# LRU output scaling moved from the Pool engine to ScalarE, the LRU square sum moved to accumulating matmuls, and the VectorE work around output pairs 0 to 2 reordered

A Trainium2 kernel in raw Bass, reviewed for correctness before it was run.

## The reference

~~~python
import jax, jax.numpy as jnp
from jax import lax
import numpy as np
D_MODEL = 2048
BATCH = 1
SEQ = 256
DEPTH = 1
CHUNK = 64
EPS = 1e-6
D_LRU = 1024
LRU_BLOCKS = 16
LRU_BLOCK = D_LRU // LRU_BLOCKS
CONV_W = 4
LRU_C = 8.0
N_HEADS = 16
N_KV = 4
Q_PER_KV = N_HEADS // N_KV
HEAD_DIM = 64
D_ATTN = N_HEADS * HEAD_DIM
D_KV = N_KV * HEAD_DIM
WINDOW = 128
WIN_CHUNKS = WINDOW // CHUNK
ROT_DIM = HEAD_DIM // 4
ROPE_THETA = 500000.0
D_IN = 2 * D_LRU + D_ATTN + 2 * D_KV
D_MIX = D_LRU + D_ATTN
N_GROUPS = 4
EXPERTS_PER_GROUP = 8
N_EXPERTS = N_GROUPS * EXPERTS_PER_GROUP
TOP_K = 2
D_EXPERT = 512
D_PLE = 256
kernel_name = "hymba_rglru_swa_hiermoe_block"
F32 = jnp.float32
NEG = -1e30
def rmsnorm(x, g):
    xf = x.astype(F32)
    y = xf * lax.rsqrt(jnp.mean(xf * xf, axis=-1, keepdims=True) + EPS) * g.astype(F32)
    return y.astype(x.dtype)
def causal_conv(x, w, b):
    c = x.shape[-1]
    y = lax.conv_general_dilated(x, w.reshape(CONV_W, 1, c).astype(x.dtype), window_strides=(1,),
                                 padding=[(CONV_W - 1, 0)], dimension_numbers=('NWC', 'WIO', 'NWC'),
                                 feature_group_count=c)
    return y + b.astype(x.dtype)
def rg_lru(xc, w_a, b_a, w_i, b_i, lam):
    bsz, s, _ = xc.shape
    xb = xc.reshape(bsz, s, LRU_BLOCKS, LRU_BLOCK)
    r = jax.nn.sigmoid(jnp.einsum('bshi,hij->bshj', xb, w_a).reshape(bsz, s, D_LRU).astype(F32) + b_a.astype(F32))
    i = jax.nn.sigmoid(jnp.einsum('bshi,hij->bshj', xb, w_i).reshape(bsz, s, D_LRU).astype(F32) + b_i.astype(F32))
    log_a = -LRU_C * r * jax.nn.softplus(-lam.astype(F32))
    a = jnp.exp(log_a)
    u = jnp.sqrt(-jnp.expm1(2.0 * log_a)) * (i * xc.astype(F32))
    def combine(left, right):
        a1, b1 = left
        a2, b2 = right
        return a1 * a2, a2 * b1 + b2
    _, h = lax.associative_scan(combine, (a, u), axis=1)
    return h.astype(xc.dtype)
def partial_rope(x, positions):
    half = ROT_DIM // 2
    inv_freq = ROPE_THETA ** (-jnp.arange(0, ROT_DIM, 2, dtype=F32) / ROT_DIM)
    ang = positions.astype(F32)[..., None] * inv_freq
    cos = jnp.cos(ang)[:, :, None, :].astype(x.dtype)
    sin = jnp.sin(ang)[:, :, None, :].astype(x.dtype)
    x1, x2, rest = x[..., :half], x[..., half:ROT_DIM], x[..., ROT_DIM:]
    return jnp.concatenate([x1 * cos - x2 * sin, x2 * cos + x1 * sin, rest], axis=-1)
def shift_chunks(t, j):
    if j == 0:
        return t
    pad = jnp.zeros_like(t[:, :j])
    return jnp.concatenate([pad, t[:, :-j]], axis=1)
def swa_sink_attention(q, k, v, sinks):
    bsz, s = q.shape[0], q.shape[1]
    nc = s // CHUNK
    qc = q.reshape(bsz, nc, CHUNK, N_KV, Q_PER_KV, HEAD_DIM)
    kc = k.reshape(bsz, nc, CHUNK, N_KV, HEAD_DIM)
    vc = v.reshape(bsz, nc, CHUNK, N_KV, HEAD_DIM)
    offs = list(range(WIN_CHUNKS - 1, -1, -1))
    kk = jnp.concatenate([shift_chunks(kc, j) for j in offs], axis=2)
    vv = jnp.concatenate([shift_chunks(vc, j) for j in offs], axis=2)
    key_off = jnp.repeat(jnp.array(offs, dtype=jnp.int32), CHUNK)
    valid = (jnp.arange(nc, dtype=jnp.int32)[:, None] - key_off[None, :]) >= 0
    valid = valid[None, :, None, None, None, :]
    scores = jnp.einsum('bnqhgd,bnkhd->bnhgqk', qc, kk).astype(F32) * (HEAD_DIM ** -0.5)
    scores = jnp.where(valid, scores, NEG)
    sink = jnp.broadcast_to(sinks.astype(F32).reshape(1, 1, N_KV, Q_PER_KV, 1, 1), scores.shape[:-1] + (1,))
    probs = jax.nn.softmax(jnp.concatenate([scores, sink], axis=-1), axis=-1)[..., :-1]
    out = jnp.einsum('bnhgqk,bnkhd->bnqhgd', probs.astype(v.dtype), vv)
    return out.reshape(bsz, s, D_ATTN)
def hier_moe(xn, w_rg, b_rg, w_re, b_re, w1, w3, w2):
    bsz, s, d = xn.shape
    t = xn.reshape(bsz * s, d)
    n = t.shape[0]
    g_probs = jax.nn.softmax((t @ w_rg).astype(F32) + b_rg.astype(F32), axis=-1)
    g_w, g_idx = lax.top_k(g_probs, 1)
    e_logits = ((t @ w_re).astype(F32) + b_re.astype(F32)).reshape(n, N_GROUPS, EXPERTS_PER_GROUP)
    e_logits = jnp.take_along_axis(e_logits, g_idx[:, :, None], axis=1)[:, 0]
    e_top, e_idx = lax.top_k(e_logits, TOP_K)
    weights = g_w * jax.nn.softmax(e_top, axis=-1)
    expert_id = g_idx * EXPERTS_PER_GROUP + e_idx
    combine = jnp.sum(jax.nn.one_hot(expert_id, N_EXPERTS, dtype=F32) * weights[..., None], axis=1)
    out = jnp.zeros((n, d), F32)
    for e in range(N_EXPERTS):
        hdn = jax.nn.silu(t @ w1[e]) * (t @ w3[e])
        out = out + combine[:, e:e + 1] * (hdn @ w2[e]).astype(F32)
    return out.reshape(bsz, s, d).astype(xn.dtype)
def setup_inputs(seed: int = 0) -> dict:
    key = jax.random.key(seed)
    ks = iter(jax.random.split(key, 40))
    nrm = lambda shape, scale: jax.random.normal(next(ks), shape, F32) * scale
    gain = lambda shape: 1.0 + 0.02 * jax.random.normal(next(ks), shape, F32)
    a0 = jax.random.uniform(next(ks), (DEPTH, D_LRU), F32, 0.9, 0.999)
    return {
        "x": nrm((BATCH, SEQ, D_MODEL), 1.0),
        "p": nrm((DEPTH, BATCH, SEQ, D_PLE), 1.0),
        "positions": jnp.broadcast_to(jnp.arange(SEQ, dtype=jnp.int32), (BATCH, SEQ)),
        "g_mix": gain((DEPTH, D_MODEL)),
        "w_in": nrm((DEPTH, D_MODEL, D_IN), D_MODEL ** -0.5),
        "conv_w": nrm((DEPTH, CONV_W, D_LRU), CONV_W ** -0.5),
        "conv_b": nrm((DEPTH, D_LRU), 0.01),
        "w_a": nrm((DEPTH, LRU_BLOCKS, LRU_BLOCK, LRU_BLOCK), LRU_BLOCK ** -0.5),
        "b_a": nrm((DEPTH, D_LRU), 0.01),
        "w_i": nrm((DEPTH, LRU_BLOCKS, LRU_BLOCK, LRU_BLOCK), LRU_BLOCK ** -0.5),
        "b_i": nrm((DEPTH, D_LRU), 0.01),
        "lam": jnp.log(a0) - jnp.log1p(-a0),
        "g_q": gain((DEPTH, HEAD_DIM)),
        "g_k": gain((DEPTH, HEAD_DIM)),
        "sinks": nrm((DEPTH, N_HEADS), 0.5),
        "g_out_lru": gain((DEPTH, D_LRU)),
        "g_out_attn": gain((DEPTH, D_ATTN)),
        "w_out": nrm((DEPTH, D_MIX, D_MODEL), D_MIX ** -0.5),
        "g_moe": gain((DEPTH, D_MODEL)),
        "w_rg": nrm((DEPTH, D_MODEL, N_GROUPS), D_MODEL ** -0.5),
        "b_rg": nrm((DEPTH, N_GROUPS), 0.01),
        "w_re": nrm((DEPTH, D_MODEL, N_EXPERTS), D_MODEL ** -0.5),
        "b_re": nrm((DEPTH, N_EXPERTS), 0.01),
        "w1": nrm((DEPTH, N_EXPERTS, D_MODEL, D_EXPERT), D_MODEL ** -0.5),
        "w3": nrm((DEPTH, N_EXPERTS, D_MODEL, D_EXPERT), D_MODEL ** -0.5),
        "w2": nrm((DEPTH, N_EXPERTS, D_EXPERT, D_MODEL), D_EXPERT ** -0.5),
        "w_ple": nrm((DEPTH, D_PLE, D_MODEL), D_PLE ** -0.5),
        "g_ple": gain((DEPTH, D_MODEL)),
        "g_pg": gain((DEPTH, D_MODEL)),
        "w_pg": nrm((DEPTH, D_MODEL, D_MODEL), D_MODEL ** -0.5),
        "b_pg": nrm((DEPTH, D_MODEL), 0.01),
    }
def reference(x, p, positions, g_mix, w_in, conv_w, conv_b, w_a, b_a, w_i, b_i, lam, g_q, g_k, sinks,
              g_out_lru, g_out_attn, w_out, g_moe, w_rg, b_rg, w_re, b_re, w1, w3, w2,
              w_ple, g_ple, g_pg, w_pg, b_pg):
    bsz, s, _ = x.shape
    h = x
    splits = [D_LRU, 2 * D_LRU, 2 * D_LRU + D_ATTN, 2 * D_LRU + D_ATTN + D_KV]
    for i in range(DEPTH):
        xn = rmsnorm(h, g_mix[i])
        z = xn @ w_in[i]
        x_lru, gate_lru, q, k, v = jnp.split(z, splits, axis=-1)
        xc = causal_conv(x_lru, conv_w[i], conv_b[i])
        y_lru = rg_lru(xc, w_a[i], b_a[i], w_i[i], b_i[i], lam[i]) * jax.nn.gelu(gate_lru)
        q = partial_rope(rmsnorm(q.reshape(bsz, s, N_HEADS, HEAD_DIM), g_q[i]), positions)
        k = partial_rope(rmsnorm(k.reshape(bsz, s, N_KV, HEAD_DIM), g_k[i]), positions)
        v = v.reshape(bsz, s, N_KV, HEAD_DIM)
        y_attn = swa_sink_attention(q, k, v, sinks[i])
        y = jnp.concatenate([rmsnorm(y_lru, g_out_lru[i]), rmsnorm(y_attn, g_out_attn[i])], axis=-1)
        h = h + y @ w_out[i]
        h = h + hier_moe(rmsnorm(h, g_moe[i]), w_rg[i], b_rg[i], w_re[i], b_re[i], w1[i], w3[i], w2[i])
        pe = rmsnorm(p[i] @ w_ple[i], g_ple[i])
        gate = jax.nn.sigmoid((rmsnorm(h, g_pg[i]) @ w_pg[i]).astype(F32) + b_pg[i].astype(F32))
        h = h + (gate * pe.astype(F32)).astype(h.dtype)
    return h
_drawn_inputs = setup_inputs
def setup_inputs(seed=0):
    import zlib
    import numpy as np
    out = dict(_drawn_inputs(seed))
    spreads = {}
    factors = {'b_a': 29.883,
     'b_i': 8.0,
     'g_k': 2.997,
     'sinks': 42.88,
     'g_out_lru': 12.336,
     'g_out_attn': 11.025,
     'b_rg': 26.94,
     'b_re': 42.716,
     'g_ple': 138.18,
     'g_pg': 67.175,
     'b_pg': 136.864,
     'g_moe': 6.461}
    for name, (base, spread) in spreads.items():
        noise = np.random.default_rng([zlib.crc32(name.encode()), seed]).standard_normal(out[name].shape)
        drawn = base * np.exp(spread * noise) if base else spread * noise
        out[name] = __import__('jax').numpy.asarray(drawn.astype(out[name].dtype))
    for name, factor in factors.items():
        out[name] = (out[name] * factor).astype(out[name].dtype)
    return out
~~~

## The kernel before

This version passed the check below.

Parts that the change does not touch are left out, as marked.

~~~python
import math
from contextlib import ExitStack
import numpy as np
import concourse.bass as bass
from concourse import mybir
P = 128
ALU = mybir.AluOpType
ACT = mybir.ActivationFunctionType
F32 = mybir.dt.float32
I32 = mybir.dt.int32
AX = mybir.AxisListType.X
T, D = 256, 2048
NT = T // P
KD = D // P
CHUNK = 64
EPS = 1e-6
D_LRU, CB = 1024, 8
CONV_W = 4
HEADS, KV, HD = 16, 4, 64
QK = HEADS + KV
ROT = HD // 4
HALF = ROT // 2
THETA = 500000.0
GROUPS, PER_GROUP = 4, 8
NE = GROUPS * PER_GROUP
D_EXP = 512
D_PLE = 256
NEG = -1e30
FAR = 1000
NL = GROUPS + NE
RING = 12
CH = 2048
WIN_GROUPS = (4, 5, 6, 0, 1, 2, 3)
WIN_CHUNKS = 4 * len(WIN_GROUPS)
BLOCKS_FROM = 4 * 3
LRU_GROUPS = 4
IN_SLOTS = (0, 1, 2, 3, 4, 5, 10, 11, 8, 9, 6, 7)
LRU_ORDER = (0, 1, 3, 4, 5, 2, 6)
S_COPIES = 2
WOUT_B = WIN_CHUNKS
WOUT_A = WIN_CHUNKS + 8
FRONT_CHUNKS = WIN_CHUNKS + 16
EXPERT_CHUNKS = 12
ROUND_CHUNKS = NE * EXPERT_CHUNKS
QUAD = 4
QUADS = NE // QUAD
SLOTS = P // QUAD
GATHERS = 4 * (QUADS + 1)
SELECTS = QUADS + 1
ROUNDS = T // SLOTS
OPEN_QUADS = 4
FULL_QUADS = QUADS - OPEN_QUADS
FULL = FULL_QUADS * QUAD
OPEN = NE - FULL
W13_CHUNKS = 8
PIECES = 4
QUAD_PAIRS = 2 * W13_CHUNKS + 2
QUAD_CHUNKS = 2 * QUAD_PAIRS
OPEN_CHUNKS = OPEN_QUADS * QUAD_CHUNKS
assert 2 * QUAD_PAIRS % RING == 0
EARLY_GATHERS = 4 * (FULL_QUADS + 1)
EARLY_SELECTS = FULL_QUADS + 1
LATE_PLACES = 3
PLACES = RING + LATE_PLACES
# ... lines 65 to 69 left out
ROUND_MAGIC = 1.5 * 2 ** 23
PI_BELOW = 3.1415925
LOADS = EXPERT_CHUNKS // 2
AHEAD = 8
AHEAD_PAIRS = 3
AWAKE = 4
PLE_STEP = {3: 0, 4: 1, 5: 2}
USED = (3, 4, 7, 8, 10, 12)
PAIRS = RING // 2
PRODUCTS = 7
IN_STEPS = 14
OUT_STEPS = 7
PAIRS_OF_OUT = 4
IN_BANKS = (4, 5, 6, 7, 2, 3, 4)
MADE_IN = 8
WHOLE_BY = {(0, 0): 4, (1, 1): 5, (0, 1): 6, (1, 0): 7}
LAST_WHOLE_BY = {(0, 2): 4, (0, 3): 5, (1, 3): 6, (1, 2): 7}
TURNS = ((0, 0), (0, 1), (1, 0), (1, 1), (0, 2), (0, 3), (1, 3), (1, 2))
SQUARES = ((0, 0), (1, 1), (0, 1), (1, 0), (0, 2), (0, 3), (1, 3), (1, 2))
SUM_BANKS = (2, 3)
TAIL_BANK, SIDE_BANK = 0, 1
ROOT_BANK = 7
LOGIT_BANKS = (2, 1)
# ... lines 93 to 127 left out
OUT_UNITS = out_units()
# ... lines 129 to 154 left out
PLACED = place_pieces()
def build(nc, x, p, positions, g_mix, w_in, conv_w, conv_b, w_a, b_a, w_i, b_i, lam, g_q, g_k, sinks,
          g_out_lru, g_out_attn, w_out, g_moe, w_rg, b_rg, w_re, b_re, w1, w3, w2,
          w_ple, g_ple, g_pg, w_pg, b_pg, out):
    with ExitStack() as ctx:
        def sb(name, shape, dt=F32):
            return ctx.enter_context(nc.sbuf_tensor(name, shape, dt))
        def sem(name):
            return ctx.enter_context(nc.semaphore(name))
# ... lines 164 to 189 left out
        def part(lo, n, *dims):
# ... lines 191 to 196 left out
                return v.rearrange("p (a b c d) -> p a b c d", a=dims[0], b=dims[1], c=dims[2])
            return v
        xl = part(0, CB * (T + 3), CB, T + 3)
        xl_flat = part(0, CB * T, CB, T)
        xc = part(2072, CB * T, CB, T)
        t1 = part(4120, CB * T, CB, T)
        t2 = part(6168, CB * T, CB, T)
        gt = part(8216, CB * T, CB, T)
        qkv = part(10264, NT * (QK + KV) * HD, NT, QK + KV, HD)
        qk, v = qkv[:, :, 0:QK, :], qkv[:, :, QK:QK + KV, :]
        yat = part(10264, NT * HEADS * HD, NT, HEADS, HD)
        vs = part(13336, NT * KV * HD, NT, KV, HD)
        kT = part(13848, KV * T, KV, T)
        sqk = [part(4120, QK * HD, QK, HD), part(6168, QK * HD, QK, HD)]
        junkB = part(4120, 2048, 2, 1024)
        ysum = part(2072, T)
        rope = part(13848, 4 * QK * HALF, 4, QK, HALF)
        prm = part(13848, P)
        gm_rows = part(14592, P)
        ones_row = part(14720, P)
        warm = part(14848, 2)
        angles = part(14000, 6 * NT * HALF, 6, NT, HALF)
        hs_flat = hs[:, :, :, :].rearrange("p t k m -> p (t k m)")
        hT_flat = hT[:, :, :].rearrange("p k t -> p (k t)")
        h_flat = h[:, :, :].rearrange("p t d -> p (t d)")
        hs_t = hs[:, :, :, :].rearrange("p t k m -> p t (k m)")
        bd = hs_flat[:, 0:2048].rearrange("p (w c j) -> p w c j", w=2, c=CB)
        S = [part(4120, HEADS * P, HEADS, P), part(6168, HEADS * P, HEADS, P)]
        qT = hs_flat[:, 2048:4096].rearrange("p (j t) -> p j t", j=CB)
        PT = hs_flat[:, 2048:4096].rearrange("p (h q) -> p h q", h=HEADS)
        yT = hs_flat[:, 2048:4096].rearrange("p (c t) -> p c t", c=CB)
        XG = part(0, 2 * KD * P, 2, KD, P)
        YG = part(8192, 512)
        H13 = part(8704, D_EXP, 4, P)
        SL = part(9216, 4 * SLOTS, 4, SLOTS)
        HDN = part(9344, 4 * SLOTS, 4, SLOTS)
        SEL = part(9472, NT * P, NT, P)
        SELW = part(9728, NT * P, NT, P)
        G = part(9984, NT * P, NT, P)
# ... lines 236 to 260 left out
        ps = ctx.enter_context(nc.psum_tensor("ps", [P, 8, 512], F32))
# ... lines 262 to 265 left out
        wr_loaded, ple_loaded = sem("wr_loaded"), sem("ple_loaded")
        wr_ready = sem("wr_ready")
        loaded = [sem(f"loaded{s}") for s in range(RING)]
        w_ple_loaded = sem("w_ple_loaded")
        ahead_loaded = [sem(f"ahead_loaded{a}") for a in range(AHEAD_PAIRS)]
        open_loaded = [sem(f"open_loaded{s}") for s in range(PLACES)]
        chunks_used, open_used = sem("chunks_used"), sem("open_used")
        consts_ready = sem("consts_ready")
        pool_step, dve_step, act_step = sem("pool_step"), sem("dve_step"), sem("act_step")
        prm_ps, prm_ready = sem("prm_ps"), sem("prm_ready")
        ss_ready, ms_ready, rstd_ready = sem("ss_ready"), sem("ms_ready"), sem("rstd_ready")
        hs_act, hs_dve, hT_ps, hT_act, hT_dve = sem("hs_act"), sem("hs_dve"), sem("hT_ps"), sem("hT_act"), sem("hT_dve")
        qkv_ready, block_ps, block_copied = sem("qkv_ready"), sem("block_ps"), sem("block_copied")
        zeroed, xc_ready = sem("zeroed"), sem("xc_ready")
        gates_ps, gates_ready, lru_act = sem("gates_ps"), sem("gates_ready"), sem("lru_act")
        lru_dve, made_pool = sem("lru_dve"), sem("made_pool")
        lam_act, lam_sum = sem("lam_act"), sem("lam_sum")
        qsq_ready, qms_ready, qr_ready, qk_ready = (
            sem("qsq_ready"), sem("qms_ready"), sem("qr_ready"), sem("qk_ready"))
        qT_ps, qT_ready, kT_ps, kT_ready = sem("qT_ps"), sem("qT_ready"), sem("kT_ps"), sem("kT_ready")
        scores_ps, S_ready, shifted, exp_ready = (
            sem("scores_ps"), sem("S_ready"), sem("shifted"), sem("exp_ready"))
        PT_ps, PT_act, PT_dve, pv_ps, yat_ready = sem("PT_ps"), sem("PT_act"), sem("PT_dve"), sem("pv_ps"), sem("yat_ready")
        yT_ps, yT_act, yT_dve = sem("yT_ps"), sem("yT_act"), sem("yT_dve")
        ssA_ps, ssB_ready, msBA_ready, rBA_ready = sem("ssA_ps"), sem("ssB_ready"), sem("msBA_ready"), sem("rBA_ready")
        pieces_added, ss1_ready, products_ps = sem("pieces_added"), sem("ss1_ready"), sem("products_ps")
        made_dve = sem("made_dve")
        xnT_ps, xnT_act, xnT_dve = sem("xnT_ps"), sem("xnT_act"), sem("xnT_dve")
        sums_made, lasts_made = sem("sums_made"), sem("lasts_made")
        slots_moved = sem("slots_moved")
        logits_ps, route_shifted, route_exp = sem("logits_ps"), sem("route_shifted"), sem("route_exp")
# ... lines 297 to 328 left out
        X_BANKS = ((4, 5), (6, 7), (0, 1), (4, 5))
        XN_BANKS = (4, 5, 6, 7)
# ... lines 331 to 368 left out
        def w_last(engine, j):
            c = pair_chunk(j) + 1
            engine.wait_ge(loaded[c % RING], landed(c))
            engine.wait_ge(products_ps, PRODUCTS * (j + 1 + LRU_GROUPS) + 4)
            return w_block(j, 1, 0)
        block = ctx.enter_context(nc.Block())
        @block.sync
        def _(sp_q):
# ... lines 377 to 379 left out
            for g, cols in enumerate(WIN_GROUPS):
                lru = g - 3
                if lru == 0:
                    sp_q.wait_ge(made_dve, 7)
                    sp_q.wait_ge(products_ps, 3)
                elif lru > 0:
                    sp_q.wait_ge(products_ps, PRODUCTS * lru)
                    if lru > 1:
                        sp_q.wait_ge(block_ps, lru - 1)
# ... lines 389 to 393 left out
            for c in range(16):
                part_, n, cq = c // 8, c // 2 % 4, c % 2
                rows4 = 8 * (1 - part_) + 4 * cq
                if c < 8:
                    sp_q.wait_ge(products_ps, PRODUCTS * (LRU_GROUPS + c // 4))
                    sp_q.wait_ge(block_ps, LRU_GROUPS - 1 + c // 4)
                elif c >= 12:
                    sp_q.wait_ge(chunks_used, WOUT_B + c - RING + 1)
# ... lines 402 to 501 left out
        def _(pool):
# ... lines 503 to 519 left out
                                   ).then_inc(rstd_ready, 1)
            norm_root(0)
            pool.memset(bd[:, :, :, :], 0.0).then_inc(zeroed, 1)
            pool.wait_ge(zeroed, 2)
            for w, src in enumerate((w_a, w_i)):
                for half in range(2):
                    pool.dma_start(bd[64 * half:64 * half + 64, w, :, 64 * half:64 * half + 64],
                                   src[0, half:2 * CB:2, :, :].rearrange("c i j -> i c j")).then_inc(bd_loaded, 16)
            for t in range(NT):
                pool.wait_ge(qms_ready, t + 1)
                pool.tensor_tensor(rqk[:, t, :], ssq[:, t, :], expo[:, :], ALU.pow).then_inc(qr_ready, 1)
            pool.memset(xl[:, :, 0:3], 0.0).then_inc(zeroed, 1)
            pool.memset(S[0][0:64, :, 0:64], NEG).then_inc(zeroed, 1)
            pool.wait_ge(msBA_ready, 1)
            pool.tensor_tensor(rstd[:, 6:8], ss[:, 6:8], expo[:, 0:2], ALU.pow).then_inc(rBA_ready, 1)
            pool.wait_ge(lru_act, 4)
            for c in range(CB):
                pool.tensor_scalar(gt[:, c, :], gt[:, c, :], prmT[:, 64 + c:65 + c], None, ALU.mult
                                   ).then_inc(made_pool, 1)
            pool.wait_ge(msBA_ready, 2)
            pool.tensor_tensor(rstd[:, 4:6], ss[:, 4:6], expo[:, 0:2], ALU.pow).then_inc(rBA_ready, 1)
            step(pool.memset(ones, 1.0))
            pool.affine_select(out=before, in_=ones, compare_op=ALU.is_gt, fill=0.0, base=0,
                               pattern=[[1, P]], channel_multiplier=-1).then_inc(route_consts, 1)
            pool.iota(slot_ids[:, :].rearrange("p (e s) -> p e s", e=QUAD), [[0, QUAD], [1, SLOTS]], base=1, channel_multiplier=0,
                      allow_small_or_imprecise_dtypes=True).then_inc(route_consts, 1)
            pool.iota(idx[:, :], [[1, NE]], base=-FAR, channel_multiplier=0,
                      allow_small_or_imprecise_dtypes=True).then_inc(route_consts, 1)
            for t in range(NT):
                norm_root(1 + t, t, 1)
            pool.wait_ge(chunks_used, FRONT_CHUNKS + EXPERT_CHUNKS + W13_CHUNKS)
            pool.dma_start(pp, p_v).then_inc(ple_loaded, 16)
            pool.dma_start(gple, g_ple.partition_broadcast(P).rearrange("p a d -> p (a d)")).then_inc(ple_loaded, 16)
            pool.wait_ge(pe_raw, 8)
# ... lines 554 to 564 left out
        def _(act):
# ... lines 566 to 597 left out
            act.dma_start(pos_i[:, :], positions[0].rearrange("(t p) -> p t", p=P),
                          allow_slow_non_contiguous=True).then_inc(small_loaded, 16)
            act.wait_ge(lam_sum, 1)
            act.activation(sp[:, 1, :], sp[:, 0, :], ACT.Exp).then_inc(lam_act, 1)
# ... lines 602 to 609 left out
            act.wait_ge(made_dve, 4)
            act.activation(ring[:, 0, :], part(0, 2048), ACT.Copy).then_inc(z_act, 1)
            act.activation(ring[:, 1, :], hs_flat[:, 2048:4096], ACT.Copy).then_inc(z_act, 1)
            act.wait_ge(lam_sum, 4)
            act.activation(trig[:, :, :, :], angles[:, 0:2, :, :], ACT.Sin).then_inc(lam_act, 1)
# ... lines 615 to 620 left out
            act.activation(vs[0:64, 1, :, :], v[64:128, 0, :, :], ACT.Copy)
            act.activation(vs[64:128, 1, :, :], v[0:64, 1, :, :], ACT.Copy).then_inc(qkv_ready, 1)
            def read_product(g, m, t, n):
                act.wait_ge(products_ps, lru_made(g, m))
                if m == 0:
                    act.wait_ge(lru_sums, 4 * g + 1)
                act.activation(lru_z(g, t, n), lru_w(g) if m == 4 else lru_x(g), ACT.Copy, scale=rstd[:, t:t + 1]
                               ).then_inc(z_act, 1)
            def copy_blocks(g):
                act.wait_ge(block_ps, g + 1)
                for b in range(2):
                    c = 4 * g + 2 * b
                    dst = xl[:, c:c + 2, 3:3 + T] if c < CB else gt[:, c - CB:c - CB + 2, :]
                    act.activation(dst, ps[:, 2 + b, :].rearrange("p (c t) -> p c t", c=2), ACT.Copy).then_inc(block_copied, 1)
            def copy_qT(t):
                act.wait_ge(qT_ps, t + 1)
# ... lines 637 to 695 left out
            for c in range(4):
                act.activation(yT[:, c, :], ps[:, 4 + c // 2, T * (c % 2):T * (c % 2) + T], ACT.Copy,
                               scale=prmT[:, 72 + c:73 + c]).then_inc(yT_act, 1)
            read_product(3, 6, 1, 0)
            copy_blocks(3)
            act.wait_ge(ssB_ready, 2)
            for c in range(CB):
                act.wait_ge(gates_ps, c + 1)
                act.activation(t1[:, c, :], ps[:, 4 + c % 4, 0:T], ACT.Sigmoid, bias=prmT[:, 40 + c:41 + c])
                act.activation(t2[:, c, :], ps[:, 4 + c % 4, T:2 * T], ACT.Sigmoid, bias=prmT[:, 48 + c:49 + c]
                               ).then_inc(gates_ready, 1)
            act.wait_ge(gates_ready, CB)
            act.wait_ge(lam_sum, 3)
            act.wait_ge(xc_ready, 2)
            for c in range(CB):
                ins = act.activation(xl_flat[:, c, :], t1[:, c, :], ACT.Exp, scale=sp[:, 1, c:c + 1])
            ins.then_inc(lru_act, 1)
            act.wait_ge(lru_act, 1)
            for c in range(CB):
                ins = act.activation(t1[:, c, :], t1[:, c, :], ACT.Tanh, scale=sp[:, 5, c:c + 1])
            step(ins)
            act.activation(t1[:, :, :], t1[:, :, :], ACT.Sqrt).then_inc(lru_act, 1)
            act.wait_ge(block_copied, 2 * LRU_GROUPS)
            act.activation(gt[:, :, :], gt[:, :, :], ACT.Gelu_apprx_tanh).then_inc(lru_act, 1)
            act.wait_ge(lru_dve, 1)
            act.activation(t1[:, :, :], gt[:, :, :], ACT.Square).then_inc(lru_act, 1)
            act.wait_ge(msBA_ready, 2)
            act.dma_start(wr[:, :, 0:GROUPS], w_rg[0].rearrange("(k p) g -> p k g", p=P)).then_inc(wr_loaded, 16)
            act.dma_start(wr[:, :, GROUPS:NL], w_re[0].rearrange("(k p) e -> p k e", p=P)).then_inc(wr_loaded, 16)
            act.wait_ge(small_loaded, 16 * 7)
            def squares(t, n):
                wait_piece(act, t, n)
                if SQUARES.index((t, n)):
                    act.wait_ge(ss1_ready, SQUARES.index((t, n)))
                act.activation(junk_h, h[:, t, 512 * n:512 * n + 512], ACT.Square, accum_out=pieces[:, 0, t, n:n + 1]
                               ).then_inc(ss1_ready, 1)
            def scale_half(t, half):
                act.activation(hs[:, t, 8 * half:8 * half + 8, :], h_by_k(t)[:, 8 * half:8 * half + 8, :], ACT.Copy,
                               scale=rstd[:, t:t + 1]).then_inc(hs_act, 1)
            def copy_turn(t, n):
                act.wait_ge(xnT_ps, turned(t, n))
                act.activation(hT[:, 4 * n:4 * n + 4, P * t:P * t + P],
                               ps[:, XN_BANKS[n], :].rearrange("p (k m) -> p k m", k=4), ACT.Copy).then_inc(xnT_act, 1)
            for t, n in ((0, 0), (1, 1), (0, 1), (1, 0)):
                squares(t, n)
# ... lines 741 to 762 left out
            def copy_pT():
                act.wait_ge(pT_ps, 1)
                act.activation(pT, ps[:, 4, :].rearrange("p (c t) -> p c t", c=2), ACT.Copy).then_inc(pT_ready, 1)
            def copy_ple(u):
                act.wait_ge(ple_ps, u + 1)
# ... lines 768 to 773 left out
            def make_h_again():
                act.wait_ge(chunks_used, FRONT_CHUNKS + EXPERT_CHUNKS)
                act.activation(h_by_k(1)[:, 8:KD, :], hs[:, 1, 8:KD, :], ACT.Copy, scale=ss[:, 7:8]).then_inc(route_exp, 1)
            def expert(n, ple=None):
                act.wait_ge(chunks_used, n * EXPERT_CHUNKS + (FRONT_CHUNKS + 8))
                act.activation(H13, ps[:, 0, :].rearrange("p (m k) -> p k m", k=4), ACT.Copy).then_inc(h13_ready, 1)
                act.wait_ge(h13T_ps, n + 1)
                act.activation(SL, ps[:, 2, 0:8 * SLOTS].rearrange("p (k s) -> p k s", k=4)[:, :, 0:SLOTS], ACT.Silu
                               ).then_inc(silu_ready, 1)
                act.wait_ge(g_ps, n + 1)
                act.activation(G, ps[:, 3, 0:T].rearrange("p (t q) -> p t q", t=NT), ACT.Copy).then_inc(g_ready, 1)
                if ple == 0:
                    copy_pT()
# ... lines 787 to 789 left out
                act.wait_ge(chunks_used, n * EXPERT_CHUNKS + (FRONT_CHUNKS + EXPERT_CHUNKS))
                act.activation(YG, ps[:, 3, :], ACT.Copy).then_inc(y_ready, 1)
            def experts(first, last, n0=0):
                with act.Fori(first, last) as i:
# ... lines 794 to 809 left out
            def copy_y(i, q):
                m = OPEN_QUADS * i + q
                act.wait_ge(open_used, w2_used(i, q, 3))
                if m >= 2:
                    act.wait_ge(piece_ps, m - 1)
                act.activation(Ys[:, m % 2, :], ps[:, 4 + m % 2, :], ACT.Copy).then_inc(y_copied, 1)
            for j in range(OPEN):
                act.wait_ge(open_used, QUAD_CHUNKS * (j // QUAD) + W13_CHUNKS * (j % QUAD + 1))
                act.activation(H13, ps[:, 0, :].rearrange("p (m k) -> p k m", k=4), ACT.Copy).then_inc(open_h13, 1)
                if j % QUAD == 0:
                    act.wait_ge(open_g_ps, j // QUAD + 1)
# ... lines 821 to 827 left out
            for i in range(PIECES):
# ... lines 829 to 832 left out
                for kk in range(2):
                    act.activation(hT_pieces[:, i % 2, kk, :], ps[:, 2, T * kk:T * kk + T], ACT.Copy,
                                   scale=gain(1, 4 * i + kk)).then_inc(turn_act, 1)
                for t in range(NT):
                    act.wait_ge(ss_ready, 1 + NT * i + t)
# ... lines 838 to 844 left out
        def _(dve):
# ... lines 846 to 873 left out
            step(dve.tensor_copy(prmT[:, :], ps[:, 1, 0:P]))
            dve.tensor_scalar(sp[:, 4, :], prmT[:, 56:64], -1.0, 0.0, ALU.mult, ALU.max).then_inc(prm_ready, 1)
            dve.wait_ge(prm_ready, 2)
            step(dve.tensor_scalar(sp[:, 5, :], prmT[:, 56:64], 0.0, None, ALU.min))
            dve.scalar_tensor_tensor(out=sp[:, 0, :], in0=sp[:, 5, :], scalar=2.0, in1=prmT[:, 56:64],
                                     op0=ALU.mult, op1=ALU.subtract).then_inc(lam_sum, 1)
            dve.wait_ge(lam_act, 1)
            dve.tensor_scalar(sp[:, 2, :], sp[:, 1, :], 1.0, None, ALU.add).then_inc(lam_sum, 1)
            dve.wait_ge(lam_sum, 2)
            dve.wait_ge(lam_act, 2)
# ... lines 884 to 891 left out
            step(dve.tensor_scalar(sp[:, 1, :], sp[:, 5, :], -8.0, None, ALU.mult))
            dve.tensor_scalar(sp[:, 5, :], sp[:, 5, :], 4.0, None, ALU.mult).then_inc(lam_sum, 1)
            dve.tensor_tensor(x_sums[2], x_block(0, 0), x_block(1, 0), ALU.subtract).then_inc(made_dve, 1)
            dve.wait_ge(made_dve, 2)
# ... lines 896 to 905 left out
            for c in (6, 7):
                dve.wait_ge(loaded[front_slot(c)], landed(c))
            dve.wait_ge(products_ps, 2)
            dve.wait_ge(made_dve, 7)
            dve.tensor_tensor(in_block(1, 0), in_block(1, 0), in_sums[1], ALU.subtract).then_inc(made_dve, 1)
# ... lines 911 to 933 left out
            def lru_column(g):
                first = BLOCKS_FROM + 4 * g
                chunks_landed(first, first + 2)
                if g:
                    dve.wait_ge(products_ps, lru_made(g - 1, 4))
                else:
                    dve.wait_ge(chunks_used, 4)
# ... lines 941 to 949 left out
            def lru_last(g):
                b21 = lru_block(g, 1, 0)
                dve.wait_ge(products_ps, lru_made(g, 1))
                dve.wait_ge(lru_sums, 4 * g + 2)
                dve.tensor_tensor(b21, b21, t_sums[1], ALU.subtract).then_inc(lru_sums, 1)
            def add_lru(g, m, t, n, first_read):
                dve.wait_ge(products_ps, lru_made(g, m))
                dve.wait_ge(z_act, S_COPIES + 4 * g + first_read)
                piece = lru_z(g, t, n)
                dve.scalar_tensor_tensor(out=piece, in0=lru_x(g) if m == 5 else lru_w(g), scalar=rstd[:, t:t + 1], in1=piece,
                                         op0=ALU.mult, op1=ALU.add).then_inc(z_dve, 1)
            for step_, (i, t, n, earlier) in enumerate(in_steps):
# ... lines 962 to 964 left out
                elif step_ == 13:
                    lru_row(0)
                dve.wait_ge(products_ps, i + 1)
                piece = area[:, 10264 + 1536 * t + 512 * (n + 1):10264 + 1536 * t + 512 * (n + 2)]
                scale = rstd[:, t:t + 1]
# ... lines 970 to 1092 left out
            for c in range(4, CB):
                dve.tensor_scalar(yT[:, c, :], ps[:, 4 + c // 2, T * (c % 2):T * (c % 2) + T],
                                  prmT[:, 72 + c:73 + c], None, ALU.mult).then_inc(yT_dve, 1)
            dve.wait_ge(ssB_ready, 2)
            dve.tensor_scalar(ss[:, 6:8], ss[:, 6:8], 1.0 / (HEADS * HD), EPS, ALU.mult, ALU.add).then_inc(msBA_ready, 1)
            def column_difference(j):
                w_arrived(dve, j)
                dve.tensor_tensor(w_sums[j][0], w_block(j, 1, 1), w_block(j, 0, 1), ALU.subtract).then_inc(sums_made, 1)
            def row_difference(j):
                b12 = w_block(j, 0, 1)
                dve.wait_ge(sums_made, 3 * j + 1)
                dve.tensor_tensor(b12, b12, w_block(j, 0, 0), ALU.subtract).then_inc(sums_made, 1)
            def cross_difference(j):
                dve.wait_ge(sums_made, 3 * j + 2)
                dve.tensor_tensor(w_sums[j][1], w_block(j, 1, 1), w_block(j, 0, 1), ALU.subtract).then_inc(sums_made, 1)
# ... lines 1108 to 1113 left out
            def y_first(j, made):
# ... lines 1115 to 1118 left out
                dve.tensor_tensor(y_sums[:, 1, :, :], y_sums[:, 0, :, :], low[0], ALU.subtract).then_inc(made_dve, 1)
            def y_last(j, made):
                low, high = y_parts(j)
                dve.wait_ge(made_dve, MADE_IN + made + 3)
                dve.tensor_tensor(y_sums[:, 3, :, :], high[0], y_sums[:, 1, :, :], ALU.subtract).then_inc(made_dve, 1)
            ADDS = ((0, SUM_BANKS, 0, 0, 0), (1, TAIL_BANK, 1, 1, 0), (2, SUM_BANKS, 0, 1, 0), (3, SIDE_BANK, 0, 0, 1),
                    (4, SUM_BANKS, 1, 1, 2), (5, TAIL_BANK, 0, 1, 3), (6, SUM_BANKS, 1, 0, 0))
            LAST_ADDS = ADDS[0:4] + ((4, TAIL_BANK, 0, 1, 3), (5, SUM_BANKS, 1, 1, 2)) + ADDS[6:7]
            def add_product(j, k):
                at, bank, t, n, earlier = (ADDS if j < PAIRS_OF_OUT - 1 else LAST_ADDS)[k]
                if bank == SUM_BANKS:
                    bank = SUM_BANKS[j % 2]
                dve.wait_ge(products_ps, PRODUCTS * (j + 1 + LRU_GROUPS) + at + 1)
                dve.wait_ge(pieces_added, out_added(j) + earlier)
                col = 512 * (2 * (j % 2) + n)
                piece = h[:, t, col:col + 512]
                scale = (6 if j < 2 else 4) + t
                dve.scalar_tensor_tensor(out=piece, in0=ps[:, bank, :], scalar=rstd[:, scale:scale + 1], in1=piece,
                                         op0=ALU.mult, op1=ALU.add).then_inc(pieces_added, 1)
            def scan(first, last):
                for c in range(first, last):
                    ins = dve.tensor_tensor_scan(xc[:, c, :], xl_flat[:, c, :], t2[:, c, :], 0.0, ALU.mult, ALU.add)
                step(ins)
            column_difference(0)
            row_difference(0)
            cross_difference(0)
            dve.wait_ge(yT_act, 4)
            dve.wait_ge(yT_dve, 4)
            dve.wait_ge(gates_ps, CB)
            y_first(0, 0)
            y_last(0, 0)
            dve.wait_ge(gates_ready, CB)
            step(dve.tensor_tensor(t2, t2, xc, ALU.mult))
            dve.wait_ge(lru_act, 2)
            step(dve.scalar_tensor_tensor(out=t1, in0=xl_flat, scalar=1.0, in1=t1, op0=ALU.add, op1=ALU.mult))
            step(dve.tensor_tensor(t2, t2, t1, ALU.mult))
            dve.wait_ge(rBA_ready, 1)
            add_product(0, 0)
            scan(0, 4)
            add_product(0, 1)
            scan(4, CB)
            add_product(0, 2)
            dve.wait_ge(lru_act, 3)
            dve.tensor_tensor(gt, gt, xc, ALU.mult).then_inc(lru_dve, 1)
            add_product(0, 3)
            last_difference(0)
            add_product(0, 4)
            dve.wait_ge(products_ps, PRODUCTS * (1 + LRU_GROUPS))
            column_difference(1)
            add_product(0, 5)
            row_difference(1)
            cross_difference(1)
            add_product(0, 6)
            add_product(1, 0)
            dve.wait_ge(lru_act, 4)
            dve.tensor_reduce(ysum, t1.rearrange("p c t -> p t c"), AX, ALU.add).then_inc(lru_dve, 1)
            add_product(1, 1)
            column_difference(2)
            add_product(1, 2)
            row_difference(2)
            add_product(1, 3)
            last_difference(1)
            add_product(1, 4)
            dve.wait_ge(made_pool, CB)
            y_first(2, 4)
            add_product(1, 5)
            y_last(2, 4)
            dve.wait_ge(ssA_ps, 1)
            dve.tensor_scalar(ss[:, 4:6], ps[:, ROOT_BANK, 0:NT], 1.0 / D_LRU, EPS, ALU.mult, ALU.add).then_inc(msBA_ready, 1)
            cross_difference(2)
            add_product(1, 6)
            dve.wait_ge(rBA_ready, 2)
            add_product(2, 0)
            column_difference(3)
            add_product(2, 1)
            row_difference(3)
            add_product(2, 2)
            cross_difference(3)
            add_product(2, 3)
            last_difference(2)
            add_product(2, 4)
            add_product(2, 5)
            dve.wait_ge(wr_loaded, 32)
            dve.tensor_tensor(wr, wr, prmT[:, 112:112 + KD].unsqueeze(2).to_broadcast([P, KD, NL]), ALU.mult
                              ).then_inc(wr_ready, 1)
            add_product(2, 6)
            def root_mean(t):
                dve.wait_ge(ss1_ready, 6 + 2 * t)
                step(dve.tensor_reduce(ss[:, t:t + 1], pieces[:, 0, t, :], AX, ALU.add))
                dve.tensor_scalar(ss[:, 2 + t:3 + t], ss[:, t:t + 1], 1.0 / D, EPS, ALU.mult, ALU.add).then_inc(ms_ready, 1)
            for k in range(4):
# ... lines 1210 to 1214 left out
            dve.wait_ge(rstd_ready, 2)
            dve.tensor_scalar(hs[:, 0, 8:KD, :], h_by_k(0)[:, 8:KD, :], rstd[:, 0:1], None, ALU.mult).then_inc(hs_dve, 1)
            def col(n):
                return rcol[:, n, :]
# ... lines 1219 to 1394 left out
            def copy_turned(i):
                dve.wait_ge(turn_ps, 2 * i + 2)
                for kk in range(2, 4):
                    dve.tensor_scalar(hT_pieces[:, i % 2, kk, :], ps[:, 3, T * (kk - 2):T * (kk - 2) + T],
                                      gain(1, 4 * i + kk), None, ALU.mult).then_inc(turn_dve, 1)
            def gate_landed(i, u):
                if u == 7 and i < PIECES - 1:
# ... lines 1402 to 1447 left out
        def _(pe_):
# ... lines 1449 to 1484 left out
            def in_product(i, y, w):
                for kk in range(8):
                    ins = mm(ps[:, IN_BANKS[i], :], y[:, kk, :], w[:, 512 * kk:512 * kk + 512],
                             start=(kk == 0), stop=(kk == 7))
                ins.then_inc(products_ps, 1)
            def in_arrived(half, n):
                first = 4 * (n + 1) + 2 * half
# ... lines 1492 to 1507 left out
            def lru_product(out_, y, w, opens):
                for kk in range(8):
                    ins = mm(out_, y[:, kk, :], w[:, kk, :], start=(opens and kk == 0), stop=(kk == 7),
                             skip_group_check=not opens)
                ins.then_inc(products_ps, 1)
            def lru_arrived(g, half):
                first = BLOCKS_FROM + 4 * g + 2 * half
# ... lines 1515 to 1668 left out
            def product(bank, y, w, first, last, frees=0):
                for kk in range(4):
                    ins = mm(ps[:, bank, :], y[:, kk, :], w[:, 512 * kk:512 * kk + 512],
                             start=(first and kk == 0), stop=(kk == 3), skip_group_check=not first)
                    if kk == 0 and frees:
                        ins.then_inc(chunks_used, frees)
                ins.then_inc(products_ps, 1)
            def arrived(j, half, n):
                chunk(pair_chunk(j) + 2 * n + half)
                return w_block(j, half, n)
            def opening(j):
# ... lines 1680 to 1682 left out
                if j == 0:
                    pe_.wait_ge(block_copied, 2 * LRU_GROUPS)
                product(bank, y_block(j, 0, 0), arrived(j, 0, 0), True, False, 4 if j else WIN_CHUNKS - 4)
                pe_.wait_ge(made_dve, MADE_IN + (4 if j < 2 else 8))
                pe_.wait_ge(sums_made, 3 * j + 2)
                if j == 0:
                    pe_.wait_ge(z_dve, 3 * LRU_GROUPS)
                else:
                    pe_.wait_ge(pieces_added, out_added(j - 1) + 6)
# ... lines 1692 to 1696 left out
            def side(j):
                if j == 0:
                    pe_.wait_ge(z_act, S_COPIES + 4 * LRU_GROUPS)
                product(SIDE_BANK, y_block(j, 0, 1), arrived(j, 1, 0), True, True)
            def column(j, frees=0):
                pe_.wait_ge(pieces_added, out_added(j) + 3)
                product(SUM_BANKS[j % 2], y_sums[:, 2, :, :], w_sums[j][0], False, False, frees)
            def tail(j):
                pe_.wait_ge(pieces_added, out_added(j) + 2)
                product(TAIL_BANK, y_sums[:, 3, :, :], arrived(j, 1, 1), False, True)
            def closing(j, read):
                pe_.wait_ge(lasts_made, j + 1)
                pe_.wait_ge(pieces_added, out_added(j) + read)
                product(SUM_BANKS[j % 2], y_block(j, 1, 1), arrived(j, 1, 0), False, True)
            for j in range(PAIRS_OF_OUT - 1):
                if j == 2:
                    pe_.wait_ge(msBA_ready, 2)
                    pe_.wait_ge(made_pool, CB)
                opening(j)
                cross(j)
                side(j)
                if j == 1:
                    pe_.wait_ge(lru_dve, 2)
                    for t in range(NT):
                        ins = mm(ps[:, ROOT_BANK, t:t + 1], ysum[:, P * t:P * t + P], ones_c[:, 0:1], start=True, stop=True)
                    ins.then_inc(ssA_ps, 1)
                column(j)
                tail(j)
                closing(j, 5)
            def turn_h(t, n):
                wait_piece(pe_, t, n)
                if t:
                    pe_.wait_ge(xnT_act, turned(0, n))
                for u in range(4):
                    k = 4 * n + u
                    ins = pe_.transpose(ps[:, XN_BANKS[n], P * u:P * u + P], h[:, t, P * k:P * k + P], ident[:, :])
                ins.then_inc(xnT_ps, 1)
            def logits(t, first, last, ends=False):
                for k in range(first, last):
                    ins = mm(ps[:, LOGIT_BANKS[t], 0:NL], hT[:, k, P * t:P * t + P], wr[:, k, :],
                             start=(k == 0), stop=ends and k == last - 1)
                if ends:
                    ins.then_inc(logits_ps, 1)
            def turn_p():
# ... lines 1741 to 1773 left out
            pe_.wait_ge(route_consts, 3)
            mm(ps[:, 5, 0:NE], before, route[:, 7, 0, :], start=True, stop=True).then_inc(rank_ps, 1)
            pe_.wait_ge(xnT_dve, 1)
            logits(1, 8, 12, True)
# ... lines 1778 to 1780 left out
            pe_.wait_ge(chosen_ready, 2)
            mm(ps[:, 4, NE:2 * NE], before, route[:, 7, 1, :], start=False, stop=True).then_inc(rank_ps, 1)
            for t in range(NT):
                ins = mm(ps[0:1, 6, 0:NE], ones[:, 0:1], route[:, 7, t, :], start=(t == 0), stop=(t == NT - 1))
# ... lines 1785 to 1791 left out
            def scatter(t, bank=4):
# ... lines 1793 to 1795 left out
                ins.then_inc(scatter_ps, 1)
            def expert_of(n0, g0, s0, quad, e, b, begins=False, ple=None, copied=0):
                n = n0 + quad * QUAD + e
                def arrived(j):
# ... lines 1800 to 2044 left out
NAMES = ["x", "p", "positions", "g_mix", "w_in", "conv_w", "conv_b", "w_a", "b_a", "w_i", "b_i", "lam", "g_q", "g_k",
         "sinks", "g_out_lru", "g_out_attn", "w_out", "g_moe", "w_rg", "b_rg", "w_re", "b_re", "w1", "w3", "w2",
         "w_ple", "g_ple", "g_pg", "w_pg", "b_pg"]
def kernel(**inputs):
# ... lines 2049 to 2054 left out
    for name in NAMES:
        a = _np.ascontiguousarray(inputs[name])
        arrays[f"in_{name}"] = a
        args[name] = nc.dram_tensor(f"in_{name}", a.shape, _mybir.dt.from_np(a.dtype), kind="ExternalInput").ap()
    args["out"] = nc.dram_tensor("out_h", (1, T, D), _mybir.dt.float32, kind="ExternalOutput").ap()
# ... lines 2060 to 2063 left out
~~~

## The change

The change shortens the path through the LRU half of the mixer into the output projection. ScalarE applies the LRU output gain to `gt` right after squaring it, so Pool no longer takes part. TensorE sums the squares itself by accumulating eight matmuls of `t1` against a ones column, which removes the VectorE reduction and its `ysum` buffer. VectorE's weight differences, recurrence scan and product additions are interleaved anew so that TensorE is fed earlier.

~~~diff
--- before.py
+++ after.py
@@ -208,9 +208,8 @@
         vs = part(13336, NT * KV * HD, NT, KV, HD)
         kT = part(13848, KV * T, KV, T)
         sqk = [part(4120, QK * HD, QK, HD), part(6168, QK * HD, QK, HD)]
         junkB = part(4120, 2048, 2, 1024)
-        ysum = part(2072, T)
         rope = part(13848, 4 * QK * HALF, 4, QK, HALF)
         prm = part(13848, P)
         gm_rows = part(14592, P)
         ones_row = part(14720, P)
@@ -277,9 +276,9 @@
         hs_act, hs_dve, hT_ps, hT_act, hT_dve = sem("hs_act"), sem("hs_dve"), sem("hT_ps"), sem("hT_act"), sem("hT_dve")
         qkv_ready, block_ps, block_copied = sem("qkv_ready"), sem("block_ps"), sem("block_copied")
         zeroed, xc_ready = sem("zeroed"), sem("xc_ready")
         gates_ps, gates_ready, lru_act = sem("gates_ps"), sem("gates_ready"), sem("lru_act")
-        lru_dve, made_pool = sem("lru_dve"), sem("made_pool")
+        lru_dve, y_scaled = sem("lru_dve"), sem("y_scaled")
         lam_act, lam_sum = sem("lam_act"), sem("lam_sum")
         qsq_ready, qms_ready, qr_ready, qk_ready = (
             sem("qsq_ready"), sem("qms_ready"), sem("qr_ready"), sem("qk_ready"))
         qT_ps, qT_ready, kT_ps, kT_ready = sem("qT_ps"), sem("qT_ready"), sem("kT_ps"), sem("kT_ready")
@@ -531,12 +530,8 @@
             pool.memset(xl[:, :, 0:3], 0.0).then_inc(zeroed, 1)
             pool.memset(S[0][0:64, :, 0:64], NEG).then_inc(zeroed, 1)
             pool.wait_ge(msBA_ready, 1)
             pool.tensor_tensor(rstd[:, 6:8], ss[:, 6:8], expo[:, 0:2], ALU.pow).then_inc(rBA_ready, 1)
-            pool.wait_ge(lru_act, 4)
-            for c in range(CB):
-                pool.tensor_scalar(gt[:, c, :], gt[:, c, :], prmT[:, 64 + c:65 + c], None, ALU.mult
-                                   ).then_inc(made_pool, 1)
             pool.wait_ge(msBA_ready, 2)
             pool.tensor_tensor(rstd[:, 4:6], ss[:, 4:6], expo[:, 0:2], ALU.pow).then_inc(rBA_ready, 1)
             step(pool.memset(ones, 1.0))
             pool.affine_select(out=before, in_=ones, compare_op=ALU.is_gt, fill=0.0, base=0,
@@ -718,8 +713,10 @@
             act.wait_ge(block_copied, 2 * LRU_GROUPS)
             act.activation(gt[:, :, :], gt[:, :, :], ACT.Gelu_apprx_tanh).then_inc(lru_act, 1)
             act.wait_ge(lru_dve, 1)
             act.activation(t1[:, :, :], gt[:, :, :], ACT.Square).then_inc(lru_act, 1)
+            for c in range(CB):
+                act.activation(gt[:, c, :], gt[:, c, :], ACT.Copy, scale=prmT[:, 64 + c:65 + c]).then_inc(y_scaled, 1)
             act.wait_ge(msBA_ready, 2)
             act.dma_start(wr[:, :, 0:GROUPS], w_rg[0].rearrange("(k p) g -> p k g", p=P)).then_inc(wr_loaded, 16)
             act.dma_start(wr[:, :, GROUPS:NL], w_re[0].rearrange("(k p) e -> p k e", p=P)).then_inc(wr_loaded, 16)
             act.wait_ge(small_loaded, 16 * 7)
@@ -1148,46 +1145,44 @@
             y_first(0, 0)
             y_last(0, 0)
             dve.wait_ge(gates_ready, CB)
             step(dve.tensor_tensor(t2, t2, xc, ALU.mult))
-            dve.wait_ge(lru_act, 2)
-            step(dve.scalar_tensor_tensor(out=t1, in0=xl_flat, scalar=1.0, in1=t1, op0=ALU.add, op1=ALU.mult))
-            step(dve.tensor_tensor(t2, t2, t1, ALU.mult))
             dve.wait_ge(rBA_ready, 1)
             add_product(0, 0)
-            scan(0, 4)
+            dve.wait_ge(products_ps, PRODUCTS * (1 + LRU_GROUPS))
+            column_difference(1)
             add_product(0, 1)
-            scan(4, CB)
+            row_difference(1)
             add_product(0, 2)
-            dve.wait_ge(lru_act, 3)
-            dve.tensor_tensor(gt, gt, xc, ALU.mult).then_inc(lru_dve, 1)
+            cross_difference(1)
             add_product(0, 3)
             last_difference(0)
             add_product(0, 4)
-            dve.wait_ge(products_ps, PRODUCTS * (1 + LRU_GROUPS))
-            column_difference(1)
+            dve.wait_ge(lru_act, 2)
+            step(dve.scalar_tensor_tensor(out=t1, in0=xl_flat, scalar=1.0, in1=t1, op0=ALU.add, op1=ALU.mult))
             add_product(0, 5)
-            row_difference(1)
-            cross_difference(1)
+            step(dve.tensor_tensor(t2, t2, t1, ALU.mult))
             add_product(0, 6)
+            scan(0, 4)
             add_product(1, 0)
-            dve.wait_ge(lru_act, 4)
-            dve.tensor_reduce(ysum, t1.rearrange("p c t -> p t c"), AX, ALU.add).then_inc(lru_dve, 1)
+            scan(4, CB)
             add_product(1, 1)
+            dve.wait_ge(lru_act, 3)
+            dve.tensor_tensor(gt, gt, xc, ALU.mult).then_inc(lru_dve, 1)
+            add_product(1, 2)
             column_difference(2)
-            add_product(1, 2)
-            row_difference(2)
             add_product(1, 3)
             last_difference(1)
             add_product(1, 4)
-            dve.wait_ge(made_pool, CB)
+            add_product(1, 5)
+            row_difference(2)
+            dve.wait_ge(y_scaled, CB)
             y_first(2, 4)
-            add_product(1, 5)
-            y_last(2, 4)
+            add_product(1, 6)
+            cross_difference(2)
             dve.wait_ge(ssA_ps, 1)
             dve.tensor_scalar(ss[:, 4:6], ps[:, ROOT_BANK, 0:NT], 1.0 / D_LRU, EPS, ALU.mult, ALU.add).then_inc(msBA_ready, 1)
-            cross_difference(2)
-            add_product(1, 6)
+            y_last(2, 4)
             dve.wait_ge(rBA_ready, 2)
             add_product(2, 0)
             column_difference(3)
             add_product(2, 1)
@@ -1709,20 +1704,21 @@
                 pe_.wait_ge(pieces_added, out_added(j) + read)
                 product(SUM_BANKS[j % 2], y_block(j, 1, 1), arrived(j, 1, 0), False, True)
             for j in range(PAIRS_OF_OUT - 1):
                 if j == 2:
-                    pe_.wait_ge(msBA_ready, 2)
-                    pe_.wait_ge(made_pool, CB)
+                    pe_.wait_ge(y_scaled, CB)
                 opening(j)
                 cross(j)
                 side(j)
-                if j == 1:
-                    pe_.wait_ge(lru_dve, 2)
-                    for t in range(NT):
-                        ins = mm(ps[:, ROOT_BANK, t:t + 1], ysum[:, P * t:P * t + P], ones_c[:, 0:1], start=True, stop=True)
-                    ins.then_inc(ssA_ps, 1)
                 column(j)
                 tail(j)
+                if j == 1:
+                    pe_.wait_ge(lru_act, 4)
+                    for t in range(NT):
+                        for c in range(CB):
+                            ins = mm(ps[:, ROOT_BANK, t:t + 1], t1[:, c, P * t:P * t + P], ones_c[:, 0:1],
+                                     start=(c == 0), stop=(c == CB - 1))
+                    ins.then_inc(ssA_ps, 1)
                 closing(j, 5)
             def turn_h(t, n):
                 wait_piece(pe_, t, n)
                 if t:
~~~

## The check

The check is the build for the chip, then a run in the instruction-level simulator with its race detector on. The run must end, and the outputs must be finite and agree with the reference within bounds. The ways it can end:

A. it passes
B. a data race: two accesses to the same memory (SBUF, PSUM or DRAM) that nothing orders, a PSUM bank conflict among them
C. a semaphore race: a wait that different increments can meet, or an increment or clear that is not ordered with a wait and can change what the wait sees
D. deadlock or hang: instructions wait on each other for ever, whether the build finds the cycle, the simulator stops, or the run times out
E. NaN or inf turns up in an output or on the way
F. wrong values: finite, but they differ from the reference by more than the check allows
G. a read of memory that was never written or still holds another tile's data, or an access out of bounds
H. the build refuses the kernel: no space, an operand or instruction that the hardware rules do not allow, or a check of the builder such as low-precision accumulation
I. the chip stops the program with an error

## The review, before the run

**`gt` on ScalarE.** The old Pool loop sat behind `pool.wait_ge(lru_act, 4)`, so the square had finished reading `gt` before anything overwrote it. The new sequence is `act.activation(t1[:, :, :], gt[:, :, :], ACT.Square).then_inc(lru_act, 1)`, followed at once by `act.activation(gt[:, c, :], gt[:, c, :], ACT.Copy, ...)`. The square reads all eight blocks of `gt` and the copies write them in place. Nothing but queue order stands between, because no `act.wait_ge(lru_act, 4)` was added.

The rest of the file does not rely on queue order for this kind of pair:
- `act.wait_ge(lru_act, 1)` stands between the Exp loop, which reads `t1`, and the Tanh loop, which rewrites it. No other dependency there needs it.
- `row_difference` waits for `sums_made, 3 * j + 1` only because `column_difference` read the block it overwrites.
- `sp[:, 1, :]` is stepped before `sp[:, 5, :]` is rewritten.
- `squares` waits on `ss1_ready` before reusing `junk_h`.

No other visible overwrite by ScalarE, VectorE or Pool of what the same engine accessed before goes without a wait. The Trainium skill page "VectorE: DVE Perf Modes" reports that a same-engine read-after-write is not made safe by engine order. It does not settle a write after a read, and streaming in order would probably give right values. A detector that wants an explicit edge will report this pair.

**`y_scaled`.** ScalarE makes 8 increments. VectorE waits for 8 before `y_first(2, 4)`, and TensorE waits for 8 before `opening(2)`. This is safe.

**`t1`.** ScalarE writes the squares after `lru_dve` 1. VectorE's last read of `t1` is stepped before that. TensorE reads after `lru_act` 4, and the later users on ScalarE, VectorE and Pool stand behind `ssA_ps` or `msBA_ready` 2. This is safe, provided the hidden `w_sums[2]` does not lie in `t1`.

**Bank 7.** The gate reads precede `lru_act` 4 in ScalarE's order. The `t=0` group closes before the `t=1` group starts. The Trainium skill page "PSUM — Partial Sum Buffer" says an opening matmul clears written bits and not data, so column 0 survives. VectorE reads after `ssA_ps`. Dropping TensorE's `msBA_ready` wait is harmless: the next visible write to bank 7 is `turn_h(t, 3)`. It waits for pieces added after `rBA_ready` 2, which already follows that read.

**`y_sums`.** `y_first(2, 4)` comes after `add_product(1, 5)`, so products 0 to 5 of pair 1 are done. `y_last(2, 4)` also follows. This is safe.

**Weight differences.** `sums_made` still runs 1–3, 4–6, 7–9 in the same order. `column_difference(1)` keeps its wait for `products_ps` 35 and now runs before `xl_flat`, `t1` and `t2` are consumed. That wait points to storage that LRU products read, not to those buffers. `cross_difference(2)` now precedes the `ssA_ps` wait.

**Deadlock.**
- `lru_act` 4 needs `lru_dve` 1, which VectorE issues after `add_product(1, 1)`.
- That addition needs only the second product of pair 1.
- `add_product(1, 5)` needs `tail(1)`, which TensorE issues before it waits for the squares.
- `closing(1)` needs 5 additions and `lasts_made` 2, both already issued by VectorE.
- The `y_scaled` wait before `opening(2)` needs only ScalarE's copies.

No cycle appears.

**Numerics and shapes.** The squares are taken before the gain, as before. `t1[:, c, P*t:P*t+P]` against `ones_c[:, 0:1]` gives `[128, 1]`, accumulated over 8 blocks. The mean and the gain are unchanged.

**Least trusted place:** the missing wait between the Square and the in-place Copy loop on `gt`. Second is the hidden placement of `w_sums[1]` and `w_sums[2]`.

Chances: A 31%, B 60%, C 1%, D 3%, E 0.5%, F 2.5%, G 0.5%, H 1%, I 0.5%.

Forecast: B

## The result

The version failed with a data race.

~~~text
RaceCondition: Single-core race (core 0)
WRITE(area) without proper synchronization with prior op READ(area) which is Activation instruction #129, but this WRITE is only synchronized with Activation instructions through #128.
Prior Instruction I-848 : ACT Activation wait:S[lru_dve]>=1 out=[dt.float32@area_set+4120:[[15128, 128], [1, 2048]]] in=[dt.float32@area_set+8216:[[15128, 128], [1, 2048]], 0, 1, 0] func=ActivationFunctionType.Square  update:S[lru_act]++1
Current Instruction I-849 : ACT Activation out=[dt.float32@area_set+8216:[[15128, 128], [1, 256]]] in=[dt.float32@area_set+8216:[[15128, 128], [1, 256]], 0, dt.float32@prmT_set+64:[[128, 128], [1, 1]], 0] func=ActivationFunctionType.Copy  update:S[y_scaled]++1
~~~

## The repair

A later version passed the same check. Against the failing version:

~~~diff
--- before.py
+++ after.py
@@ -708,18 +708,19 @@
             act.wait_ge(lru_act, 1)
             for c in range(CB):
                 ins = act.activation(t1[:, c, :], t1[:, c, :], ACT.Tanh, scale=sp[:, 5, c:c + 1])
             step(ins)
             act.activation(t1[:, :, :], t1[:, :, :], ACT.Sqrt).then_inc(lru_act, 1)
             act.wait_ge(block_copied, 2 * LRU_GROUPS)
             act.activation(gt[:, :, :], gt[:, :, :], ACT.Gelu_apprx_tanh).then_inc(lru_act, 1)
             act.wait_ge(lru_dve, 1)
             act.activation(t1[:, :, :], gt[:, :, :], ACT.Square).then_inc(lru_act, 1)
+            act.wait_ge(lru_act, 4)
             for c in range(CB):
                 act.activation(gt[:, c, :], gt[:, c, :], ACT.Copy, scale=prmT[:, 64 + c:65 + c]).then_inc(y_scaled, 1)
             act.wait_ge(msBA_ready, 2)
             act.dma_start(wr[:, :, 0:GROUPS], w_rg[0].rearrange("(k p) g -> p k g", p=P)).then_inc(wr_loaded, 16)
             act.dma_start(wr[:, :, GROUPS:NL], w_re[0].rearrange("(k p) e -> p k e", p=P)).then_inc(wr_loaded, 16)
             act.wait_ge(small_loaded, 16 * 7)
             def squares(t, n):
                 wait_piece(act, t, n)
                 if SQUARES.index((t, n)):
~~~

## Why

**The fault.** The change moves the in-place gain on `gt` from Pool to ScalarE and leaves out the wait that ordered it after the square. Before the change, Pool ran `pool.wait_ge(lru_act, 4)` and then rewrote `gt` block by block. After it, ScalarE runs these lines back to back:

- `act.activation(t1[:, :, :], gt[:, :, :], ACT.Square).then_inc(lru_act, 1)`
- `act.activation(gt[:, c, :], gt[:, c, :], ACT.Copy, scale=prmT[:, 64 + c:65 + c]).then_inc(y_scaled, 1)`, for `c` from 0 to 7

**Reading the message.** `gt` is `part(8216, CB * T, CB, T)` and `t1` is `part(4120, CB * T, CB, T)`. The prior instruction, I-848, reads 2048 elements at `area` 8216 and writes 2048 elements at 4120, so it is the Square. The current one, I-849, reads and writes 256 elements at 8216 with its scale at `prmT` 64. That is the Copy with `c = 0`: it writes the first block of `gt` while the Square's read of the whole of `gt` has no completion edge to it.

**What was ordered.** The Square waits for `lru_dve` 1. VectorE raises that with `dve.tensor_tensor(gt, gt, xc, ALU.mult).then_inc(lru_dve, 1)`, after `dve.wait_ge(lru_act, 3)`. The third increment of `lru_act` comes from the `Gelu_apprx_tanh` activation, the ScalarE instruction just before the Square. So by way of VectorE the Copy is ordered after Gelu but not after the Square. This fits "only synchronized with Activation instructions through #128", with the Square as #129. That #128 is Gelu is read from code order; the message does not name it. The report also shows that the detector does not take the order of ScalarE's own queue as synchronization for a write after a read.

**The repair.** Its one line is `act.wait_ge(lru_act, 4)` between the Square and the loop. The increments of `lru_act` in view are:

1. the last Exp
2. the Sqrt
3. the Gelu
4. the Square

The value 4 is therefore reached only when the Square has completed. One wait covers all eight copies, since all of them stand behind it in ScalarE's queue; they need no wait among themselves, since each rewrites a different block of `gt`. It cannot block for ever, because the Square stands earlier in the same queue and does not depend on the copies.

This is a real edge from the read's completion to the overwrite, so it removes the unordered pair and does not merely hide it from the check. It puts back on ScalarE the condition that Pool had before the change.

**What has nothing to do with it.** The repair leaves the rest of the change as it was: the matmul sum over `t1`, the dropped `ysum`, the new VectorE order, the `y_scaled` waits, and TensorE's lost `msBA_ready` wait. The repaired version passed, so none of these fails this check.

**Not settled.** The result prints a single report. Whether copies 1 to 7 would each have been reported was not run, though the Square reads their blocks in the same way. Nothing shows whether the values of the failing version would have been right.

## On a chip

Harm looks unlikely, but nothing shown measures a ScalarE write after a read. The Trainium skill page "ScalarE: Activation LUTs" gives about 0.83 ns per element and an overlap of about 93 ns between back-to-back ACTIVATEs; if the Square streams its 2048 elements in order, it has left block 0 some 1,500 ns before it ends, and block 7 is rewritten only after the seven copies of blocks 0 to 6. This is an inference from that page, not a run.

## The review in hindsight

The review was right in letter and cause. The deciding step was to compare the old and new owner of the write. The Pool loop stood behind `pool.wait_ge(lru_act, 4)`, and in the new sequence "Nothing but queue order stands between, because no `act.wait_ge(lru_act, 4)` was added." The repair adds exactly that line.

What turned the missing wait into a forecast was its survey of other same-engine pairs, such as `act.wait_ge(lru_act, 1)` between the Exp loop that reads `t1` and the Tanh loop that rewrites it. That showed from the printed code that this kernel gives the surveyed pairs an explicit edge.

Its second doubt, the hidden placement of `w_sums[1]` and `w_sums[2]`, came to nothing: the repaired version leaves that order as it was and passed.

## What to carry to other kernels

When an in-place write moves from one engine to another, carry over every wait that ordered it after an earlier access to the same memory, even when the earlier reader is now on the same engine. The race detector here did not accept queue order on ScalarE as an edge between a read and a later overwrite, so the second instruction needs an explicit drain before it or a wait, direct or by way of another engine, that cannot be met before the first one has completed. To see which edges really exist, follow the semaphore values backwards: here the path through VectorE stopped at `lru_act` 3, one increment short of the Square.
